# A change to a kernel

A Trainium2 kernel in Tile for eight cores. Each change is traced through the code before it is run; then its result is given, and at the end why.

## The inputs

From the reference program:

~~~python
D_MODEL = 1024
BATCH = 1
SEQ = 1024
DEPTH = 1
D_HEAD = 64
A_WIDTH = D_MODEL // 4
B_HEADS = (D_MODEL // 2) // D_HEAD
B_WIDTH = B_HEADS * D_HEAD
C_WIDTH = D_MODEL // 4
D_MIX = A_WIDTH + B_WIDTH + C_WIDTH
SPLIT_SIZES = (A_WIDTH, A_WIDTH, A_WIDTH,
               B_WIDTH, B_WIDTH, B_WIDTH,
               C_WIDTH, C_WIDTH)
IN_COLS = sum(SPLIT_SIZES)
DILATED_BRANCHES = ((128, 1), (512, 4), (2048, 16))
BLK = 128
NUM_BUCKETS = 32
MAX_DISTANCE = 2048
SHORT_CONV = 3
CONFORMER_CONV = 31
FFN_CONV = 3
D_FF = ((8 * D_MODEL // 3 + 127) // 128) * 128
EPS = 1e-6
NEG = -1e30
kernel_name = 'hybrid_shortconv_dilatedattn_conformer_trunk'
_drawn_inputs = setup_float32
def setup_float32(seed: int = 0) -> dict:
    key = jax.random.key(0)
    ks = jax.random.split(key, 20)
    f32 = jnp.float32
    def nrm(k, shape, scale):
        return jax.random.normal(k, shape, f32) * scale
    return {
        'x': nrm(ks[0], (BATCH, SEQ, D_MODEL), 1.0),
        'norm_mix_g': 1.0 + nrm(ks[1], (DEPTH, D_MODEL), 0.02),
        'w_in': nrm(ks[2], (DEPTH, D_MODEL, IN_COLS), D_MODEL ** -0.5),
        'conv_a_w': nrm(ks[3], (DEPTH, SHORT_CONV, A_WIDTH), SHORT_CONV ** -0.5),
        'conv_c_w': nrm(ks[4], (DEPTH, CONFORMER_CONV, C_WIDTH), CONFORMER_CONV ** -0.5),
        'conv_c_b': nrm(ks[5], (DEPTH, C_WIDTH), 0.02),
        'ln_c_g': 1.0 + nrm(ks[6], (DEPTH, C_WIDTH), 0.02),
        'ln_c_b': nrm(ks[7], (DEPTH, C_WIDTH), 0.02),
        'out_norm_g': 1.0 + nrm(ks[8], (DEPTH, D_MIX), 0.02),
        'w_out': nrm(ks[9], (DEPTH, D_MIX, D_MODEL), D_MIX ** -0.5),
        'norm_ffn_g': 1.0 + nrm(ks[10], (DEPTH, D_MODEL), 0.02),
        'w_up': nrm(ks[11], (DEPTH, D_MODEL, 2 * D_FF), D_MODEL ** -0.5),
        'conv_f_w': nrm(ks[12], (DEPTH, FFN_CONV, 2 * D_FF), FFN_CONV ** -0.5),
        'w_down': nrm(ks[13], (DEPTH, D_FF, D_MODEL), D_FF ** -0.5),
        'rel_bias': nrm(ks[14], (NUM_BUCKETS, B_HEADS), 0.5),
        'final_g': 1.0 + nrm(ks[15], (D_MODEL,), 0.02),
    }
def setup_float32(seed=0):
    import zlib
    import numpy as np
    out = dict(_drawn_inputs(seed))
    spreads = {}
    factors = {'conv_c_b': 3.675,
     'ln_c_g': 5.919,
     'ln_c_b': 7.292,
     'out_norm_g': 3.947,
     'norm_ffn_g': 5.157,
     'final_g': 2.867}
    for name, (base, spread) in spreads.items():
        noise = np.random.default_rng([zlib.crc32(name.encode()), seed]).standard_normal(out[name].shape)
        drawn = base * np.exp(spread * noise) if base else spread * noise
        out[name] = __import__('jax').numpy.asarray(drawn.astype(out[name].dtype))
    for name, factor in factors.items():
        out[name] = (out[name] * factor).astype(out[name].dtype)
    return out
def setup_inputs():
    return {k: jnp.asarray(v).astype(jnp.bfloat16) for k, v in setup_float32(0).items()}
~~~

## The kernel

This version passes the check below. Parts that the changes do not touch are left out, as marked.

~~~python
import math
import ml_dtypes
import numpy as np
import concourse.bass as bass
import concourse.tile as tile
from concourse import mybir
from concourse.libnrt import PhysicalAddress, get_dma_mask_from_physical, logical_to_physical_core_id
BF = mybir.dt.bfloat16
F32 = mybir.dt.float32
AF = mybir.ActivationFunctionType
ALU = mybir.AluOpType
AX = mybir.AxisListType
NEG = -1e30
EPS = 1e-6
S = 1024
D = 1024
DFF = 2816
L1, L3 = 383, 255
def input_shard_spec():
    return {}
def _bucket(dist):
    d = np.maximum(dist, 1).astype(np.float32)
    large = 16 + (np.log(d / np.float32(16)) / np.float32(math.log(128.0)) * np.float32(16)).astype(np.int32)
    large = np.minimum(large, 31)
    return np.where(dist < 16, dist, large)
# ... lines 26 to 32 left out
    m3 = np.arange(L3)
# ... lines 34 to 46 left out
def _consts():
    ident = np.eye(128, dtype=np.float32)
    p = np.arange(128)
    A2 = np.zeros((128, 4, 128), np.float32)
    for r in range(4):
        A2[p, r, 4 * (p % 32) + r] = 1
    A3 = np.zeros((128, 8, 128), np.float32)
    for i in range(8):
        A3[p, i, 8 * (p % 16) + i] = 1
    A2T = np.ascontiguousarray(A2.transpose(2, 1, 0))
    A3T = np.ascontiguousarray(A3.transpose(2, 1, 0))
    m2 = (p[:, None] // 32 == np.arange(4)[None]).astype(np.float32)
    m3 = (p[:, None] // 16 == np.arange(8)[None]).astype(np.float32)
    return np.concatenate(
        [ident, -ident[::-1], A2.reshape(128, -1), A3.reshape(128, -1), m2, m3, A2T.reshape(128, -1), A3T.reshape(128, -1)], axis=1
    ).astype(ml_dtypes.bfloat16)
def kernel(tc, ins, outs):
    nc = tc.nc
    out = outs[0]
    x = ins["x"][0]
    w_in = ins["w_in"][0].rearrange("(k p) n -> p k n", p=128)
    w_out = ins["w_out"][0]
# ... lines 69 to 74 left out
    cst_t = nc.inline_tensor(_consts(), name="c_cst")
# ... lines 76 to 78 left out
    scr = nc.dram_tensor("c_scr", [1, ohw], BF)
    I32 = mybir.dt.int32
    scv = nc.dram_tensor("c_scv", [S, 64], BF)
    pid = nc.sync.partition_id()
    from contextlib import ExitStack
    with ExitStack() as st:
# ... lines 85 to 88 left out
        early = early_cm.enter_context(tc.sbuf_pool(name="early", bufs=1))
        def PS(shape, dt=F32, name="ps"):
            return psum.tile(shape, dt, name=name, tag="ps")
        MS = mybir.EngineType
        ms1 = ExitStack()
        ms1.enter_context(tc.manual_schedule(engines={MS.PE, MS.Activation, MS.DVE, MS.Pool, MS.SP}))
        rb = pool.tile([33, 1], BF, name="rb")
        nc.vector.memset(rb[32:33, :], 1.0)
        xts = []
        xT = early.tile([128, 8, 32 + S], BF, name="xT")
        vec = early.tile([70, 128], BF, name="vec")
        vecb = early.tile([28, 128], BF, name="vecb")
        cfl = pool.tile([44, 3, 128], BF, name="cf")
        VO = {}
        rows = [0, 0]
        def vrow(eng, which, nm, src, n):
            t = (vec, vecb)[which]
            r = rows[which]
            eng.dma_start(out=t[r : r + n, :], in_=src)
            VO[nm] = (which, r)
            rows[which] += n
        wqkv = early.tile([128, 8, 192], BF, name="wqkv")
        oht = early.tile([33, ohw], BF, name="oht")
        idn = pool.tile([128, 256], BF, name="idn")
        cst = early.tile([128, 3084], BF, name="cst")
        nc.scalar.dma_start(out=idn[:], in_=cst_t[:, 0:256])
        nc.scalar.dma_start(out=oht[:], in_=oh_t[:, :])
        ident = idn[:, 0:128]
        nflip = idn[:, 128:256]
        A2 = cst[:, 0:512].rearrange("p (r q) -> p r q", r=4)
        A3 = cst[:, 512:1536].rearrange("p (r q) -> p r q", r=8)
        mk2 = cst[:, 1536:1540]
        mk3 = cst[:, 1540:1548]
        A2T = cst[:, 1548:2060].rearrange("p (r q) -> p r q", r=4)
        A3T = cst[:, 2060:3084].rearrange("p (r q) -> p r q", r=8)
        vrow(nc.scalar, 0, "g_mix", ins["norm_mix_g"][0].rearrange("(k p) -> k p", p=128), 8)
        vrow(nc.scalar, 0, "cc", ins["conv_c_w"][0].rearrange("j (h p) -> (j h) p", p=128), 62)
        def load_x(i):
            xt = early.tile([128, D], BF, name="xt", tag="xt", bufs=8)
            nc.sync.dma_start(out=xt[:], in_=x[128 * i : 128 * i + 128, :])
            xts.append(xt)
        load_x(0)
        nc.sync.dma_start(out=rb[0:32, :], in_=ins["rel_bias"][:, bass.ds(pid, 1)])
        for i in range(1, 6):
            load_x(i)
        def load_wqkv(j):
            nc.sync.dma_start(
                out=wqkv[:, :, 64 * j : 64 * j + 64],
                in_=w_in[:, :, bass.ds(pid * 64 + 768 + 512 * j, 64)],
            )
# ... lines 139 to 143 left out
        hmask = pool.tile([128, 1], F32, name="hmask")
        nc.sync.dma_start(out=hmask[:], in_=hm_t[bass.ds(pid, 1), :].rearrange("a p -> p a"))
        Rr = early.tile([128, 32 + S], F32, name="Rr")
        ones = pool.tile([128, 4, 128], BF, name="ones")
# ... lines 148 to 151 left out
        one1 = pool.tile([128, 1], F32, name="one1")
        nc.vector.memset(one1[:], 1.0)
        nc.gpsimd.memset(xT[:, :, 0:32], 0.0)
        nc.gpsimd.memset(Rr[:, 0:32], 0.0)
        oT = [psacc.tile([128, 512], F32, name=f"oT{i}") for i in range(2)]
        def warm(n):
            wt = PS([128, 512], name="warm")
            for _ in range(n):
                nc.tensor.matmul(wt[:], lhsT=ones[:, 3, :], rhs=ones[:].rearrange("p a b -> p (a b)"), start=True, stop=True, skip_group_check=True)
        w_c = early.tile([128, 8, 512], BF, name="w_c")
        w_a = early.tile([128, 8, 768], BF, name="w_a")
        dg = early.tile([128, 62, 128], BF, name="dg")
        P1 = early.tile([128, 8, 256], BF, name="P1")
        P2a = early.tile([128, 4, 256], BF, name="P2a")
        P2b = early.tile([128, 4, 128], BF, name="P2b")
        P3 = early.tile([128, 8, 128], BF, name="P3")
        PT = [early.tile([128, 8, 128], BF, name=f"PT{i}") for i in range(5)]
        qa = early.tile([65, S], BF, name="qa")
        ka = early.tile([65, S], BF, name="ka")
        dr = early.tile([65, 1024], BF, name="dr")
        num = early.tile([64, 1024], BF, name="num")
        Vb = []
        for b in range(3):
            vb = early.tile([128, 8, 128], BF, name=f"V{b}")
# ... lines 176 to 179 left out
        onec = pool.tile([128, 3], BF, name="onec")
# ... lines 181 to 183 left out
        gate = pool.tile([64, 2], BF, name="gate")
        ysend = pool.tile([64, 8, 130], BF, name="ysend")
        yrecv = pool.tile([128, 8, 130], BF, name="yrecv")
        nc.vector.memset(ysend[:, 0, 0:2], 0.0)
        mhalf = pool.tile([128, 4], F32, name="mhalf")
        nc.gpsimd.memset(mhalf[:], -0.5)
        cmat = pool.tile([128, 2, 128], BF, name="cmat")
        nc.gpsimd.memset(cmat[:, 1, :], -1.0 / 256)
        warm(4)
        offs = np.cumsum([0] + [a.shape[1] for a in oh])
# ... lines 194 to 197 left out
        bvt = early.tile([128, nb], BF, name="bvt")
# ... lines 199 to 201 left out
        bvec = early.tile([nb, 128], BF, name="bvec")
        nc.vector.tensor_copy(bvec[:], bq[:])
        nc.gpsimd.dma_start(out=scr[:, :].rearrange("o (b p) -> (o b) p", p=128), in_=bvec[:])
        T12 = early.tile([128, 2, 256], BF, name="T12")
        T3 = early.tile([128, 128], BF, name="T3")
        T1, T2 = T12[:, 0, :], T12[:, 1, :]
        nc.sync.dma_start(out=T12[:], in_=bass.AP(scr, 0, [[1, 128], [L1, 2], [1, 256]]))
        nc.sync.dma_start(out=T3[:], in_=bass.AP(scr, int(offs[2]), [[1, 128], [1, 128]]))
        for kk in range(2):
            nc.sync.dma_start(out=w_c[:, 4 * kk : 4 * kk + 4, :], in_=w_in[:, 4 * kk : 4 * kk + 4, 2304:2816])
        nc.sync.dma_start(out=cst[:], in_=cst_t[:, 256:3340])
        vrow(nc.sync, 1, "ca", ins["conv_a_w"][0].rearrange("j (h p) -> (j h) p", p=128), 6)
        vrow(nc.sync, 1, "cb", ins["conv_c_b"][0].rearrange("(h p) -> h p", p=128), 2)
        vrow(nc.sync, 1, "lg", ins["ln_c_g"][0].rearrange("(h p) -> h p", p=128), 2)
        vrow(nc.sync, 1, "lb", ins["ln_c_b"][0].rearrange("(h p) -> h p", p=128), 2)
        vrow(nc.sync, 1, "gob", ins["out_norm_g"][0, 256:768].rearrange("(h p) -> h p", p=128), 4)
        woa = early.tile([128, 2, D], BF, name="woa")
        wob = early.tile([128, 4, D], BF, name="wob")
        woc = early.tile([128, 2, D], BF, name="woc")
        vrow(nc.sync, 1, "goa", ins["out_norm_g"][0, 0:256].rearrange("(h p) -> h p", p=128), 2)
        vrow(nc.sync, 1, "goc", ins["out_norm_g"][0, 768:1024].rearrange("(h p) -> h p", p=128), 2)
        vrow(nc.sync, 1, "gf", ins["norm_ffn_g"][0].rearrange("(h p) -> h p", p=128), 8)
        nc.sync.dma_start(out=wob[:], in_=w_out[256:768, :].rearrange("(k p) n -> p k n", p=128))
        gfin = pool.tile([128, D], BF, name="gfin")
        wup01 = pool.tile([128, 2, 8, 2, 256], BF, name="wup01", tag="gather")
        wup = []
        def load_wup(t, c):
            for hf in range(2):
                o = hf * DFF + 256 * c
                nc.sync.dma_start(out=t[:, :, hf, :], in_=w_up[:, :, o : o + 256])
            wup.append(t)
        vecT = [pool.tile([128, 70], F32, name="vecT"), pool.tile([128, 28], F32, name="vecTb")]
        def vtrans(which):
            n = rows[which]
            vps = PS([128, n], BF, name="vps")
            nc.tensor.transpose(vps[:], (vec, vecb)[which][0:n, :], ident[0:n, 0:n])
            nc.vector.tensor_copy(vecT[which][:, 0:n], vps[:])
        def V(nm, i=0):
            w, r = VO[nm]
            return vecT[w][:, r + i : r + i + 1]
        ss = pool.tile([128, 8], F32, name="ss")
        rs = pool.tile([128, 8], F32, name="rs")
        rsb = pool.tile([128, 2, 8], BF, name="rsb")
        junk = early.tile([128, D], BF, name="junk")
        id32 = early.tile([128, 128], BF, name="id32")
        def xtile(i):
            tp = PS([128, 8, 128], BF, name="tp")
            for k in range(8):
                nc.tensor.transpose(tp[:, k, :], xts[i][:, 128 * k : 128 * k + 128], ident)
            nc.scalar.activation(junk[:], xts[i][:], AF.Square, accum_out=ss[:, i : i + 1])
            nc.vector.tensor_copy(xT[:, :, 32 + 128 * i : 160 + 128 * i], tp[:])
        def rstd(n):
            g = slice(4 * n, 4 * n + 4)
            nc.gpsimd.tensor_scalar(rs[:, g], ss[:, g], D * EPS, None, op0=ALU.add)
            nc.gpsimd.tensor_tensor(rs[:, g], rs[:, g], mhalf[:], op=ALU.pow)
            nc.gpsimd.tensor_copy(rsb[:, 0, g], rs[:, g])
            nc.gpsimd.tensor_tensor(rsb[:, 1, g], rs[:, g], rsb[:, 0, g], op=ALU.subtract)
        def rows_of_rstd(n):
            rp = PS([128, 4, 128], name="rrp")
            for j in range(4):
                for w in range(2):
                    nc.tensor.matmul(
                        rp[:, j, :],
                        lhsT=rsb[:, w, 4 * n + j : 4 * n + j + 1].to_broadcast([128, 128]),
                        rhs=id32[:],
                        start=(w == 0),
                        stop=(w == 1),
                    )
            return Rr[:, 32 + 512 * n : 544 + 512 * n], rp[:].rearrange("p j q -> p (j q)")
        zps = {}
        def zqk(n, lo=0, hi=8):
            xs = slice(32 + 512 * n, 544 + 512 * n)
            if lo == 0:
                zps[n] = PS([128, 512], name="zqk")
            for k in range(lo, hi):
                nc.tensor.matmul(zps[n][:], lhsT=wqkv[:, k, 0:128], rhs=xT[:, k, xs], start=(k == 0), stop=(k == 7))
        def zv(i):
            for k in range(8):
                nc.tensor.matmul(
                    zvp[:, i, :], lhsT=xT[:, k, 32 + 128 * i : 160 + 128 * i], rhs=wqkv[:, k, 128:192], start=(k == 0), stop=(k == 7)
                )
        def evac(n):
            sl = slice(512 * n, 512 * n + 512)
            xs = slice(32 + 512 * n, 544 + 512 * n)
            nc.vector.scalar_tensor_tensor(qa[0:64, sl], zps[n][0:64, :], -0.125, Rr[0:64, xs], op0=ALU.mult, op1=ALU.mult)
            nc.vector.tensor_tensor(ka[0:64, sl], zps[n][64:128, :], Rr[64:128, xs], op=ALU.mult)
# ... lines 288 to 291 left out
        dga = 0
        def dgs(n, eng=nc.gpsimd):
            nonlocal dga
            for i in range(dga, dga + n):
                h, j = i // 31, i % 31
                eng.tensor_scalar(dg[:, 2 * j + h, :], ident, V("cc", 2 * j + h), 0.5, op0=ALU.mult, op1=ALU.mult)
            dga += n
# ... lines 299 to 310 left out
        xtile(7)
        nc.scalar.copy(*rr0)
        dgs(10, nc.vector)
        rstd(1)
        rs32 = pool.tile([128, 8], F32, name="rs32")
# ... lines 316 to 324 left out
        for k in range(8):
            w = wqkv[:, k, 128:192]
            nc.scalar.mul(w, w, V("g_mix", k))
        zvp = PS([128, 8, 64], name="zv")
        for i in range(8):
            zv(i)
        pact = nc.scalar.partition_id() * 128
        ppool = nc.gpsimd.partition_id() * 128
        hTo = early.tile([128, 8, 160], BF, name="hTo")
        xTo = pool.tile([128, 8, 130], BF, name="xTo")
        for k in range(8):
            nc.scalar.activation(hTo[:, k, :], xT[:, k, bass.ds(pact, 160)], AF.Copy, scale=V("g_mix", k))
        for i in range(8):
            nc.scalar.mul(Vb[0][:, i, 0:64], zvp[:, i, :], rs32[:, i : i + 1])
        nc.sync.dma_start(out=scv[:, :].rearrange("(i p) c -> p i c", p=128), in_=Vb[0][:, :, 0:64])
        nc.sync.dma_start(out=woa[:], in_=w_out[0:256, :].rearrange("(k p) n -> p k n", p=128))
        nc.sync.dma_start(
            out=Vb[1][:, :, 0:64].rearrange("p (r n) c -> p r n c", r=4),
            in_=bass.AP(scv, 0, [[4 * 64, 128], [64, 4], [512 * 64, 2], [1, 64]]),
        )
        nc.sync.dma_start(out=Vb[2][:, :, 0:64], in_=scv[:, :].rearrange("(p i) c -> p i c", i=8))
        nc.sync.dma_start(out=woc[:], in_=w_out[768:1024, :].rearrange("(k p) n -> p k n", p=128))
        for kk in range(2):
            nc.sync.dma_start(out=w_a[:, 4 * kk : 4 * kk + 4, :], in_=w_in[:, 4 * kk : 4 * kk + 4, 0:768])
        nc.sync.dma_start(out=cfl[:], in_=ins["conv_f_w"][0].rearrange("j (m p) -> m j p", p=128))
        nc.sync.dma_start(out=gfin[:], in_=ins["final_g"][:].unsqueeze(0).to_broadcast([128, D]))
        for c in range(2):
            load_wup(wup01[:, c], c)
        ro = pool.tile([128, 160], BF, name="ro")
        nc.gpsimd.tensor_copy(ro[:], Rr[:, bass.ds(ppool, 160)])
        nc.gpsimd.tensor_tensor(hTo[:], hTo[:], ro[:].unsqueeze(1).to_broadcast([128, 8, 160]), op=ALU.mult)
        dgs(62 - dga)
        u = pool.tile([128, 2, 160], BF, name="u")
        def cproj(h):
            cp = PS([128, 2, 160], name="cp")
            for j in (1, 0):
                for k in range(8):
                    c = 256 * j + 128 * h
                    nc.tensor.matmul(cp[:, j, :], lhsT=w_c[:, k, c : c + 128], rhs=hTo[:, k, :], start=(k == 0), stop=(k == 7))
            th = pool.tile([128, 160], F32, name=f"sig{h}")
            nc.scalar.activation(th[:], cp[:, 1, :], AF.Tanh, scale=0.5)
            return lambda: nc.vector.scalar_tensor_tensor(u[:, h, :], th[:], 1.0, cp[:, 0, :], op0=ALU.add, op1=ALU.mult)
        asb = pool.tile([128, 2, 3, 132], BF, name="asb")
        aps = {}
        def aproj(h, js):
            if js[0] == 0:
                aps[h] = PS([128, 3, 132], name="ap")
            ap = aps[h]
            for j in js:
                c = 256 * j + 128 * h
                for k in range(8):
                    nc.tensor.matmul(ap[:, j, :], lhsT=w_a[:, k, c : c + 128], rhs=hTo[:, k, 28:160], start=(k == 0), stop=(k == 7))
            if js[-1] == 2:
                nc.scalar.copy(asb[:, h, :, :], ap[:])
# ... lines 379 to 383 left out
        nm = pool.tile([128, 24], F32, name="nm")
        m2 = nm[:, 8:16].rearrange("p (n r) -> p n r", n=2)
        def score(dst, q, k, bias):
            nc.tensor.matmul(dst, lhsT=q, rhs=k, start=True, stop=False)
            nc.tensor.matmul(dst, lhsT=nflip, rhs=bias, start=False, stop=True)
        def rmin(dst, src):
            nc.vector.tensor_reduce(dst, src, axis=AX.X, op=ALU.min)
        def ex(dst, src, c):
            nc.scalar.activation(dst, src, AF.Exp, bias=nm[:, c : c + 1], scale=-1.0)
        def qb(n):
            return q64[:, 128 * n : 128 * n + 128]
        def g1(n):
            sp = PS([128, 2, 256], name="sp")
            for j in range(2):
                score(sp[:, j, :], qb(n + j), k64[:, 128 * (n + j - 1) : 128 * (n + j + 1)], T1)
            rmin(nm[:, n : n + 2], sp[:])
            return sp
        def g1e():
            sp = PS([128, 512], name="sp")
            score(sp[:, 0:256], qb(7), k64[:, 768:1024], T1)
            score(sp[:, 256:384], qb(0), k64[:, 0:128], T1[:, 128:256])
            rmin(nm[:, 7:8], sp[:, 0:256])
            rmin(nm[:, 0:1], sp[:, 256:384])
            return sp
        def g2(rr):
            sp = PS([128, 2, 256], name="sp")
            for j in range(2):
                r = 2 * rr + j
                score(sp[:, j, :], q4[:, r, 128:256], k4[:, r, :], T2)
            rmin(m2[:, 1, 2 * rr : 2 * rr + 2], sp[:])
            for j in range(2):
                r = 2 * rr + j
                ex(P2a[:, r, :], sp[:, j, :], 12 + r)
        def g2e():
            sp = PS([128, 4, 128], name="sp")
            for r in range(4):
                score(sp[:, r, :], q4[:, r, 0:128], k4[:, r, 0:128], T2[:, 128:256])
            rmin(m2[:, 0, :], sp[:])
            for r in range(4):
                ex(P2b[:, r, :], sp[:, r, :], 8 + r)
        def g3(h):
            sp = PS([128, 4, 128], name="sp")
            for j in range(4):
                i = 4 * h + j
                score(sp[:, j, :], q8[:, i, :], k8[:, i, :], T3)
            rmin(nm[:, 16 + 4 * h : 20 + 4 * h], sp[:])
            for j in range(4):
                i = 4 * h + j
                ex(P3[:, i, :], sp[:, j, :], 16 + i)
        uc = pool.tile([128, 2, 130], BF, name="uc")
        cps = []
        def conv(h, lo, hi):
            if lo == 0:
                cps.append(PS([128, 130], name="cvp"))
            for j in range(lo, hi):
                nc.tensor.matmul(cps[h][:], lhsT=dg[:, 2 * j + h, :], rhs=u[:, h, j : j + 130], start=(j == 0), stop=(j == 30))
            if hi == 31:
                nc.scalar.activation(uc[:, h, :], cps[h][:], AF.Identity, bias=V("cb", h))
        g2(0)
        g2(1)
        g2e()
        X2 = pool.tile([128, 4, 2, 4], BF, name="X2")
# ... lines 446 to 453 left out
        X3 = pool.tile([128, 8, 8], BF, name="X3")
# ... lines 455 to 460 left out
        s1s = [g1(1), g1(3)]
        nc.scalar.copy(xTo[:], xT[:, :, bass.ds(pact + 30, 130)])
        u0 = cproj(0)
        vtrans(1)
        mpb = PS([128, 112], name="mp")
        mp, bs = mpb[:, 0:16], mpb[:, 16:112]
        for r in range(4):
            nc.tensor.matmul(mp[:, 0:8], lhsT=A2[:, r, :], rhs=X2[:, r, :, :], start=(r == 0), stop=(r == 3))
        for i in range(8):
            nc.tensor.matmul(mp[:, 8:16], lhsT=A3[:, i, :], rhs=X3[:, i, :], start=(i == 0), stop=(i == 7))
        s1s.append(g1(5))
        s1s.append(g1e())
        mj = pool.tile([128, 8], BF, name="mj")
        nc.vector.tensor_copy(mj[:], mp[:, 0:8])
        nc.vector.tensor_tensor(mj[:], mp[:, 8:16], mj[:], op=ALU.min)
        u0()
        conv(0, 0, 14)
        nc.vector.tensor_tensor(mj[:], mj[:], nm[:, 0:8], op=ALU.min)
        nc.vector.tensor_copy(nm[:, 0:8], mj[:])
        def ex1(lo, hi):
            for n in range(lo, hi):
                ex(P1[:, n, :], s1s[(n - 1) // 2][:, (n - 1) % 2, :], n)
        ex(P1[:, 0, 128:256], s1s[3][:, 256:384], 0)
        ex1(1, 4)
        for r in range(4):
            nc.tensor.matmul(bs[:, 8 * r : 8 * r + 8], lhsT=A2T[:, r, :], rhs=mj[:], start=True, stop=True)
        for i in range(8):
            nc.tensor.matmul(bs[:, 32 + 8 * i : 40 + 8 * i], lhsT=A3T[:, i, :], rhs=mj[:], start=True, stop=True)
        wt = pool.tile([128, 24], F32, name="wt")
        bx = pool.tile([128, 96], F32, name="bx")
# ... lines 491 to 511 left out
        def pv(bank, dst, v, p, last=False):
            nc.tensor.matmul(dst, lhsT=v, rhs=p, start=first[bank], stop=last, skip_group_check=True)
            first[bank] = False
        o4 = [t[:].rearrange("p (s r) -> p r s", r=4) for t in oT]
        o8 = [t[:].rearrange("p (s r) -> p r s", r=8) for t in oT]
        def wscale(t, c):
            nc.vector.tensor_scalar(t, t, wt[:, c : c + 1], None, op0=ALU.mult)
        def tr(g, blocks, eng):
            tp = PS([128, 8, 128], BF, name="ptp")
            for i, b in enumerate(blocks):
                nc.tensor.transpose(tp[:, i, :], b, ident)
            n = len(blocks)
            (nc.vector.tensor_copy if eng else nc.scalar.copy)(PT[g][:, 0:n, :], tp[:, 0:n, :])
        b1 = [(n, j) for n in range(8) for j in range(2) if n + j]
        def pv1(g, bl):
            for i, (n, j) in enumerate(bl):
                pv(n // 4, oT[n // 4][:, 128 * (n % 4) : 128 * (n % 4) + 128], Vb[0][:, n - 1 + j, :], PT[g][:, i, :], last=(n % 4 == 3 and j == 1))
        u1 = cproj(1)
        for r in range(4):
            wscale(P2a[:, r, :], 12 + r)
        tr(2, [P2a[:, r, 128 * j : 128 * j + 128] for r in range(4) for j in range(2)], 1)
        for i in range(8):
# ... lines 534 to 542 left out
        for bk in range(2):
            for i in range(8):
                pv(bk, o8[bk][:, i, :], Vb[2][:, i, :], PT[4][:, i, 64 * bk : 64 * bk + 64])
        tr(1, [P1[:, n, 128 * j : 128 * j + 128] for n, j in b1[7:]], 0)
        for r in range(4):
            pv(0, o4[0][:, r, :], Vb[1][:, 2 * r, :], PT[3][:, r, :])
        u1()
        pv1(0, b1[:7])
        conv(0, 14, 24)
        pv1(1, b1[7:])
        def wobg(eng, h):
            if eng is nc.scalar:
                eng.mul(wob[:, h, :], wob[:, h, :], V("gob", h))
            else:
                eng.tensor_scalar(wob[:, h, :], wob[:, h, :], V("gob", h), None, op0=ALU.mult)
        for h in range(2):
            wobg(nc.gpsimd, h)
        goch = pool.tile([128, 2], F32, name="goch")
        lbh = pool.tile([128, 2], F32, name="lbh")
# ... lines 562 to 565 left out
        ya = pool.tile([128, 2, 130], BF, name="ya")
        yaf = pool.tile([128, 2, 130], F32, name="yaf")
        ah = pool.tile([128, 2, 132], F32, name="ah")
        ta = [pool.tile([128, 130], F32, name=f"ta{h}") for h in range(2)]
        def apath(h):
            nc.gpsimd.tensor_tensor(ah[:, h, :], asb[:, h, 2, :], asb[:, h, 0, :], op=ALU.mult)
            nc.vector.tensor_scalar(ta[h][:], ah[:, h, 0:130], V("ca", h), None, op0=ALU.mult)
            for j in (1, 2):
                nc.vector.scalar_tensor_tensor(ta[h][:], ah[:, h, j : j + 130], V("ca", 2 * j + h), ta[h][:], op0=ALU.mult, op1=ALU.add)
            nc.vector.tensor_tensor(yaf[:, h, :], asb[:, h, 1, 2:132], ta[h][:], op=ALU.mult)
        mid = pool.tile([2, 2], BF, name="mid")
        nc.vector.tensor_scalar(mid[:], ident[0:2, 0:2], hmask[0:2, :], None, op0=ALU.mult)
        nc.vector.tensor_scalar(gfin[:], gfin[:], 32.0, None, op0=ALU.mult)
        def row_rstd(nm, sq, n, col, po, halo=None):
            st_ = po[:, 140:142]
            for c, t in ((0, 2), (1, 0)):
                for h in range(n):
                    nc.tensor.matmul(st_[:, c : c + 1], lhsT=sq[:, h, t : t + 128], rhs=onec[:, col : col + 1], start=(h == 0), stop=(h == n - 1))
            yield
            r_ = pool.tile([128, 2], BF, name=nm + "r")
            sb_ = pool.tile([128, 2], F32, name=nm + "b")
            nc.scalar.activation(sb_[:], st_, AF.Copy, bias=EPS)
            nc.gpsimd.tensor_tensor(r_[:], sb_[:], mhalf[:, 0:2], op=ALU.pow)
            yield
            nc.tensor.matmul(po[:, 2:130], lhsT=r_[:, 0:1].to_broadcast([128, 128]), rhs=ident, start=True, stop=True)
            nc.tensor.matmul(po[:, 0:2], lhsT=r_[0:2, 1:2].to_broadcast([2, 128]), rhs=halo if halo is not None else ident[0:2, 0:2], start=True, stop=True)
            yield po[:, 0:130]
        def cpath():
# ... lines 594 to 597 left out
            sq2 = pool.tile([128, 2, 130], BF, name="sq2")
            nc.scalar.activation(sq2[:], cen[:], AF.Square)
            dc = pool.tile([128, 2, 130], F32, name="dc")
# ... lines 601 to 608 left out
            du = pool.tile([128, 2, 130], F32, name="du")
            nc.vector.tensor_tensor(du[:], dc[:], rc.unsqueeze(1).to_broadcast([128, 2, 130]), op=ALU.mult)
            ec = pool.tile([128, 2, 130], F32, name="ec")
# ... lines 612 to 616 left out
            sqc = pool.tile([128, 2, 130], BF, name="sqc")
# ... lines 618 to 627 left out
        yc = pool.tile([128, 2, 130], BF, name="yc")
        cgen = cpath()
        rdb = pool.tile([128, 8], BF, name="rden")
        dps = PS([128, 8], name="dps")
        nc.vector.tensor_copy(dr[64:65, 0:512], oT[0][64:65, :])
        nc.scalar.copy(dr[64:65, 512:1024], oT[1][64:65, :])
        nc.scalar.copy(num[:, 0:512], oT[0][0:64, :])
        nc.scalar.copy(num[:, 512:1024], oT[1][0:64, :])
        conv(0, 24, 31)
        conv(1, 0, 6)
        for bk in range(2):
            for j in range(4):
                n = 4 * bk + j
                nc.tensor.matmul(dps[:, n : n + 1], lhsT=dr[64:65, 128 * n : 128 * n + 128], rhs=ones[64:65, 3, 0:1], start=True, stop=True)
        with nc.allow_low_precision("the product is rounded to bf16"):
            nc.vector.reciprocal(rdb[:], dps[:])
        conv(1, 6, 14)
# ... lines 645 to 661 left out
        misc = [psacc.tile([128, 512], F32, name=f"oT{i}") for i in range(2)]
        def mslices(m0):
            nm = min(3, 8 - m0)
            return nm, slice(m0, m0 + nm), [slice(128 * m, 128 * m + 128) for m in range(m0, m0 + nm)]
        x2b = pool.tile([128, 8, 130], F32, name="x2p")
        x2T = pool.tile([128, 8, 130], BF, name="x2T")
        sqf = pool.tile([128, 8, 130], BF, name="sqf")
        xg = pool.tile([128, 8, 130], BF, name="xg")
        rbn = pool.tile([128, 130], F32, name="rbn")
        sqb = pool.tile([128, 4, 130], BF, name="sqb")
        sq3 = pool.tile([128, 2, 130], BF, name="sq3")
        cfT = pool.tile([128, 3, 44], F32, name="cfT")
        opb = {}
        def outb(m0):
            nm, mt, mc = mslices(m0)
            op = opb[m0] = PS([128, nm, 130], name="op")
            for j in range(nm):
                for h in range(4):
                    nc.tensor.matmul(op[:, j, :], lhsT=wob[:, h, mc[j]], rhs=yrecv[:, 2 * h, :], start=(h == 0), stop=(h == 3))
        rbg = row_rstd("rb", sqb, 4, 1, misc[0][:, 256:512])
        ra = row_rstd("ra", sq3, 2, 0, misc[1][:, 256:512])
        conv(1, 14, 31)
        for h in range(2, 4):
            wobg(nc.scalar, h)
# ... lines 686 to 694 left out
        for j in range(3):
            nc.tensor.transpose(cfps[:, j, 0:44], cfl[:, j, :], ident[0:44, 0:44])
        warm(2)
        nc.vector.tensor_copy(yrecv[64:128, 0:8:2, :], yrecv[0:64, 1:8:2, :])
# ... lines 699 to 708 left out
        nc.scalar.activation(sq3[:], yaf[:], AF.Square)
# ... lines 710 to 715 left out
        for h in range(2):
            nc.vector.scalar_tensor_tensor(ya[:, h, :], yaf[:, h, :], V("goa", h), rap, op0=ALU.mult, op1=ALU.mult)
        for m0 in (0, 3, 6):
            nm, mt, mc = mslices(m0)
# ... lines 720 to 735 left out
                    nc.vector.tensor_scalar(xg[:, m0 + j, :], x2T[:, m0 + j, :], V("gf", m0 + j), None, op0=ALU.mult)
        early_cm.close()
        late = st.enter_context(tc.sbuf_pool(name="late", bufs=1, reuse_waits="tile"))
        for c in range(2, 11):
            t = late.tile([128, 8, 2, 256], BF, name=f"wup{c}")
            if c == 4:
# ... lines 742 to 744 left out
        for c in range(11):
            t = late.tile([128, 2, D], BF, name=f"wdn{c}")
            nc.sync.dma_start(out=t[:], in_=w_down[:, 2 * c : 2 * c + 2, :])
            wdn.append(t)
        h2T = pool.tile([128, 8, 130], BF, name="h2T")
        rfs = pool.tile([128, 130], F32, name="rfs_sb")
        gT = late.tile([128, 22, 128], BF, name="gT")
        wk = st.enter_context(tc.sbuf_pool(name="wk", bufs=4))
        def upmm(m, src):
            up = PS([128, 2, 130], name="up")
            for j in range(2):
                for k in range(8):
                    nc.tensor.matmul(up[:, j, :], lhsT=wup[m // 2][:, k, j, 128 * (m % 2) : 128 * (m % 2) + 128], rhs=src[:, k, :], start=(k == 0), stop=(k == 7))
            return up
# ... lines 759 to 761 left out
        NE = 3
# ... lines 763 to 769 left out
        dn = [psacc.tile([128, 512], F32, name=f"oT{i}") for i in range(2)]
# ... lines 771 to 773 left out
        def down(m, hs=(0, 1)):
            for h in hs:
                nc.tensor.matmul(
                    dn[h][:],
                    lhsT=gT[:, m, :],
                    rhs=wdn[m // 2][:, m % 2, 512 * h : 512 * h + 512],
                    start=False,
                    stop=(m == 21),
                    skip_group_check=True,
                )
        for m in range(22):
            if m < NE:
                up = wk.tile([128, 2, 130], F32, name="upn", tag="upn", bufs=3)
# ... lines 787 to 801 left out
            for j in range(2):
                ci = 22 * j + m
                t = wk.tile([128, 128], F32, name=f"t{j}", tag=f"t{j}")
# ... lines 805 to 810 left out
            sg = wk.tile([128, 128], F32, name="sg", tag="sg")
# ... lines 812 to 821 left out
        fs = pool.tile([128, 4], F32, name="fs")
        jk = late.tile([128, 512], BF, name="jk")
# ... lines 824 to 829 left out
        NP = 4
        W = D // NP
        hs = [slice(W * h, W * h + W) for h in range(NP)]
        obs = []
        for h in range(NP):
            ob = late.tile([128, W], BF, name=f"ob{h}")
# ... lines 836 to 838 left out
        oall = pool.tile([128, 8, D], BF, name="oall", tag="gather")
# ... lines 840 to 867 left out
~~~

## The check

Each version is built for the chip and then run in the instruction-level simulator with its race detector on. The run must end, and the outputs must be finite and agree with the reference within bounds. A version can fail by a data race, a semaphore race, a deadlock, NaN or inf, wrong values, a read of memory that it has not written, or a refusal by the build. The simulator fills memory that was never written with NaN and refuses most reads of bytes that still belong to an earlier tile. Tile gives a tile its slot at its first write; tiles of one tag take their slots in the order in which the code first writes them, while other ready work may be reordered; a deadlock over slots is found when the kernel is built.

## Change 1, to the kernel above

~~~diff
--- before.py
+++ after.py
@@ -47,18 +47,12 @@
 def _consts():
     ident = np.eye(128, dtype=np.float32)
     p = np.arange(128)
-    A2 = np.zeros((128, 4, 128), np.float32)
-    for r in range(4):
-        A2[p, r, 4 * (p % 32) + r] = 1
-    A3 = np.zeros((128, 8, 128), np.float32)
-    for i in range(8):
-        A3[p, i, 8 * (p % 16) + i] = 1
-    A2T = np.ascontiguousarray(A2.transpose(2, 1, 0))
-    A3T = np.ascontiguousarray(A3.transpose(2, 1, 0))
+    i32 = (p[:, None] % 32 == np.arange(32)[None]).astype(np.float32)
+    i16 = (p[:, None] % 16 == np.arange(16)[None]).astype(np.float32)
     m2 = (p[:, None] // 32 == np.arange(4)[None]).astype(np.float32)
     m3 = (p[:, None] // 16 == np.arange(8)[None]).astype(np.float32)
     return np.concatenate(
-        [ident, -ident[::-1], A2.reshape(128, -1), A3.reshape(128, -1), m2, m3, A2T.reshape(128, -1), A3T.reshape(128, -1)], axis=1
+        [ident, -ident[::-1], i32, i16, m2, m3], axis=1
     ).astype(ml_dtypes.bfloat16)
 def kernel(tc, ins, outs):
     nc = tc.nc
@@ -109,27 +103,25 @@
             rows[which] += n
         wqkv = early.tile([128, 8, 192], BF, name="wqkv")
         oht = early.tile([33, ohw], BF, name="oht")
-        idn = pool.tile([128, 256], BF, name="idn")
-        cst = early.tile([128, 3084], BF, name="cst")
-        nc.scalar.dma_start(out=idn[:], in_=cst_t[:, 0:256])
+        idn = pool.tile([128, 316], BF, name="idn")
+        A23 = early.tile([128, 1552], BF, name="A23")
+        nc.scalar.dma_start(out=idn[:], in_=cst_t[:, :])
         nc.scalar.dma_start(out=oht[:], in_=oh_t[:, :])
         ident = idn[:, 0:128]
         nflip = idn[:, 128:256]
-        A2 = cst[:, 0:512].rearrange("p (r q) -> p r q", r=4)
-        A3 = cst[:, 512:1536].rearrange("p (r q) -> p r q", r=8)
-        mk2 = cst[:, 1536:1540]
-        mk3 = cst[:, 1540:1548]
-        A2T = cst[:, 1548:2060].rearrange("p (r q) -> p r q", r=4)
-        A3T = cst[:, 2060:3084].rearrange("p (r q) -> p r q", r=8)
+        i32, i16, mk2, mk3 = idn[:, 256:288], idn[:, 288:304], idn[:, 304:308], idn[:, 308:316]
+        A2 = A23[:, 0:512].rearrange("p (r q) -> p r q", r=4)
+        A3 = A23[:, 512:1536].rearrange("p (r q) -> p r q", r=8)
         vrow(nc.scalar, 0, "g_mix", ins["norm_mix_g"][0].rearrange("(k p) -> k p", p=128), 8)
         vrow(nc.scalar, 0, "cc", ins["conv_c_w"][0].rearrange("j (h p) -> (j h) p", p=128), 62)
         def load_x(i):
             xt = early.tile([128, D], BF, name="xt", tag="xt", bufs=8)
             nc.sync.dma_start(out=xt[:], in_=x[128 * i : 128 * i + 128, :])
             xts.append(xt)
-        load_x(0)
+        for i in range(3):
+            load_x(i)
         nc.sync.dma_start(out=rb[0:32, :], in_=ins["rel_bias"][:, bass.ds(pid, 1)])
-        for i in range(1, 6):
+        for i in range(3, 6):
             load_x(i)
         def load_wqkv(j):
             nc.sync.dma_start(
@@ -151,6 +143,7 @@
         nc.vector.memset(ones[:, 2, :], 1.0 / 1024)
         one1 = pool.tile([128, 1], F32, name="one1")
         nc.vector.memset(one1[:], 1.0)
+        nc.vector.memset(A23[:], 0.0)
         nc.gpsimd.memset(xT[:, :, 0:32], 0.0)
         nc.gpsimd.memset(Rr[:, 0:32], 0.0)
         oT = [psacc.tile([128, 512], F32, name=f"oT{i}") for i in range(2)]
@@ -205,24 +198,25 @@
         T12 = early.tile([128, 2, 256], BF, name="T12")
         T3 = early.tile([128, 128], BF, name="T3")
         T1, T2 = T12[:, 0, :], T12[:, 1, :]
-        nc.sync.dma_start(out=T12[:], in_=bass.AP(scr, 0, [[1, 128], [L1, 2], [1, 256]]))
-        nc.sync.dma_start(out=T3[:], in_=bass.AP(scr, int(offs[2]), [[1, 128], [1, 128]]))
-        for kk in range(2):
-            nc.sync.dma_start(out=w_c[:, 4 * kk : 4 * kk + 4, :], in_=w_in[:, 4 * kk : 4 * kk + 4, 2304:2816])
-        nc.sync.dma_start(out=cst[:], in_=cst_t[:, 256:3340])
         vrow(nc.sync, 1, "ca", ins["conv_a_w"][0].rearrange("j (h p) -> (j h) p", p=128), 6)
         vrow(nc.sync, 1, "cb", ins["conv_c_b"][0].rearrange("(h p) -> h p", p=128), 2)
         vrow(nc.sync, 1, "lg", ins["ln_c_g"][0].rearrange("(h p) -> h p", p=128), 2)
         vrow(nc.sync, 1, "lb", ins["ln_c_b"][0].rearrange("(h p) -> h p", p=128), 2)
         vrow(nc.sync, 1, "gob", ins["out_norm_g"][0, 256:768].rearrange("(h p) -> h p", p=128), 4)
+        vrow(nc.sync, 1, "goa", ins["out_norm_g"][0, 0:256].rearrange("(h p) -> h p", p=128), 2)
+        vrow(nc.sync, 1, "goc", ins["out_norm_g"][0, 768:1024].rearrange("(h p) -> h p", p=128), 2)
+        vrow(nc.sync, 1, "gf", ins["norm_ffn_g"][0].rearrange("(h p) -> h p", p=128), 8)
+        nc.sync.dma_start(out=T12[:], in_=bass.AP(scr, 0, [[1, 128], [L1, 2], [1, 256]]))
+        nc.sync.dma_start(out=T3[:], in_=bass.AP(scr, int(offs[2]), [[1, 128], [1, 128]]))
+        for kk in range(2):
+            nc.sync.dma_start(out=w_c[:, 4 * kk : 4 * kk + 4, :], in_=w_in[:, 4 * kk : 4 * kk + 4, 2304:2816])
         woa = early.tile([128, 2, D], BF, name="woa")
         wob = early.tile([128, 4, D], BF, name="wob")
         woc = early.tile([128, 2, D], BF, name="woc")
-        vrow(nc.sync, 1, "goa", ins["out_norm_g"][0, 0:256].rearrange("(h p) -> h p", p=128), 2)
-        vrow(nc.sync, 1, "goc", ins["out_norm_g"][0, 768:1024].rearrange("(h p) -> h p", p=128), 2)
-        vrow(nc.sync, 1, "gf", ins["norm_ffn_g"][0].rearrange("(h p) -> h p", p=128), 8)
         nc.sync.dma_start(out=wob[:], in_=w_out[256:768, :].rearrange("(k p) n -> p k n", p=128))
+        nc.sync.dma_start(out=woa[:], in_=w_out[0:256, :].rearrange("(k p) n -> p k n", p=128))
         gfin = pool.tile([128, D], BF, name="gfin")
+        gfr = early.tile([1, D], BF, name="gfr")
         wup01 = pool.tile([128, 2, 8, 2, 256], BF, name="wup01", tag="gather")
         wup = []
         def load_wup(t, c):
@@ -310,7 +304,12 @@
         xtile(6)
         xtile(7)
         nc.scalar.copy(*rr0)
-        dgs(10, nc.vector)
+        for lo, n, w, src in ((0, 4, 4, i32), (512, 8, 8, i16)):
+            nc.vector.tensor_copy(
+                A23[:, lo : lo + 129 * n].rearrange("p (r c) -> p r c", c=129)[:, :, 0:128:w],
+                src.unsqueeze(1).to_broadcast([128, n, 128 // w]),
+            )
+        dgs(8, nc.vector)
         rstd(1)
         rs32 = pool.tile([128, 8], F32, name="rs32")
         nc.gpsimd.tensor_scalar(rs32[:], rs[:], 32.0, None, op0=ALU.mult)
@@ -326,30 +325,20 @@
             w = wqkv[:, k, 128:192]
             nc.scalar.mul(w, w, V("g_mix", k))
         zvp = PS([128, 8, 64], name="zv")
-        for i in range(8):
+        def vevac(lo, hi):
+            nc.vector.tensor_tensor(
+                Vb[0][:, lo:hi, 0:64], zvp[:, lo:hi, :], rs32[:, lo:hi].unsqueeze(2).to_broadcast([128, hi - lo, 64]), op=ALU.mult
+            )
+        for i in range(4):
             zv(i)
+        vevac(0, 4)
         pact = nc.scalar.partition_id() * 128
+        pdve = nc.vector.partition_id() * 128
         ppool = nc.gpsimd.partition_id() * 128
         hTo = early.tile([128, 8, 160], BF, name="hTo")
         xTo = pool.tile([128, 8, 130], BF, name="xTo")
         for k in range(8):
             nc.scalar.activation(hTo[:, k, :], xT[:, k, bass.ds(pact, 160)], AF.Copy, scale=V("g_mix", k))
-        for i in range(8):
-            nc.scalar.mul(Vb[0][:, i, 0:64], zvp[:, i, :], rs32[:, i : i + 1])
-        nc.sync.dma_start(out=scv[:, :].rearrange("(i p) c -> p i c", p=128), in_=Vb[0][:, :, 0:64])
-        nc.sync.dma_start(out=woa[:], in_=w_out[0:256, :].rearrange("(k p) n -> p k n", p=128))
-        nc.sync.dma_start(
-            out=Vb[1][:, :, 0:64].rearrange("p (r n) c -> p r n c", r=4),
-            in_=bass.AP(scv, 0, [[4 * 64, 128], [64, 4], [512 * 64, 2], [1, 64]]),
-        )
-        nc.sync.dma_start(out=Vb[2][:, :, 0:64], in_=scv[:, :].rearrange("(p i) c -> p i c", i=8))
-        nc.sync.dma_start(out=woc[:], in_=w_out[768:1024, :].rearrange("(k p) n -> p k n", p=128))
-        for kk in range(2):
-            nc.sync.dma_start(out=w_a[:, 4 * kk : 4 * kk + 4, :], in_=w_in[:, 4 * kk : 4 * kk + 4, 0:768])
-        nc.sync.dma_start(out=cfl[:], in_=ins["conv_f_w"][0].rearrange("j (m p) -> m j p", p=128))
-        nc.sync.dma_start(out=gfin[:], in_=ins["final_g"][:].unsqueeze(0).to_broadcast([128, D]))
-        for c in range(2):
-            load_wup(wup01[:, c], c)
         ro = pool.tile([128, 160], BF, name="ro")
         nc.gpsimd.tensor_copy(ro[:], Rr[:, bass.ds(ppool, 160)])
         nc.gpsimd.tensor_tensor(hTo[:], hTo[:], ro[:].unsqueeze(1).to_broadcast([128, 8, 160]), op=ALU.mult)
@@ -440,8 +429,28 @@
             if hi == 31:
                 nc.scalar.activation(uc[:, h, :], cps[h][:], AF.Identity, bias=V("cb", h))
         g2(0)
+        for i in range(4, 6):
+            zv(i)
         g2(1)
+        for i in range(6, 8):
+            zv(i)
         g2e()
+        vevac(4, 8)
+        nc.sync.dma_start(out=scv[:, :].rearrange("(i p) c -> p i c", p=128), in_=Vb[0][:, :, 0:64])
+        nc.sync.dma_start(out=woc[:], in_=w_out[768:1024, :].rearrange("(k p) n -> p k n", p=128))
+        nc.sync.dma_start(
+            out=Vb[1][:, :, 0:64].rearrange("p (r n) c -> p r n c", r=4),
+            in_=bass.AP(scv, 0, [[4 * 64, 128], [64, 4], [512 * 64, 2], [1, 64]]),
+        )
+        nc.sync.dma_start(out=Vb[2][:, :, 0:64], in_=scv[:, :].rearrange("(p i) c -> p i c", i=8))
+        for kk in range(2):
+            nc.sync.dma_start(out=w_a[:, 4 * kk : 4 * kk + 4, :], in_=w_in[:, 4 * kk : 4 * kk + 4, 0:768])
+        nc.sync.dma_start(out=cfl[:], in_=ins["conv_f_w"][0].rearrange("j (m p) -> m j p", p=128))
+        nc.sync.dma_start(out=gfr[:], in_=ins["final_g"][:].unsqueeze(0))
+        for c in range(2):
+            load_wup(wup01[:, c], c)
+        mpb = PS([128, 112], name="mp")
+        mp, bs = mpb[:, 0:16], mpb[:, 16:112]
         X2 = pool.tile([128, 4, 2, 4], BF, name="X2")
         nc.vector.tensor_tensor(
             X2[:],
@@ -458,23 +467,24 @@
             mk3.unsqueeze(1).to_broadcast([128, 8, 8]),
             op=ALU.mult,
         )
+        def wobg(eng, h):
+            if eng is nc.scalar:
+                eng.mul(wob[:, h, :], wob[:, h, :], V("gob", h))
+            else:
+                eng.tensor_scalar(wob[:, h, :], wob[:, h, :], V("gob", h), None, op0=ALU.mult)
         s1s = [g1(1), g1(3)]
-        nc.scalar.copy(xTo[:], xT[:, :, bass.ds(pact + 30, 130)])
+        s1s.append(g1(5))
+        s1s.append(g1e())
         u0 = cproj(0)
         vtrans(1)
-        mpb = PS([128, 112], name="mp")
-        mp, bs = mpb[:, 0:16], mpb[:, 16:112]
         for r in range(4):
             nc.tensor.matmul(mp[:, 0:8], lhsT=A2[:, r, :], rhs=X2[:, r, :, :], start=(r == 0), stop=(r == 3))
         for i in range(8):
             nc.tensor.matmul(mp[:, 8:16], lhsT=A3[:, i, :], rhs=X3[:, i, :], start=(i == 0), stop=(i == 7))
-        s1s.append(g1(5))
-        s1s.append(g1e())
+        wobg(nc.scalar, 2)
         mj = pool.tile([128, 8], BF, name="mj")
         nc.vector.tensor_copy(mj[:], mp[:, 0:8])
         nc.vector.tensor_tensor(mj[:], mp[:, 8:16], mj[:], op=ALU.min)
-        u0()
-        conv(0, 0, 14)
         nc.vector.tensor_tensor(mj[:], mj[:], nm[:, 0:8], op=ALU.min)
         nc.vector.tensor_copy(nm[:, 0:8], mj[:])
         def ex1(lo, hi):
@@ -482,10 +492,11 @@
                 ex(P1[:, n, :], s1s[(n - 1) // 2][:, (n - 1) % 2, :], n)
         ex(P1[:, 0, 128:256], s1s[3][:, 256:384], 0)
         ex1(1, 4)
+        u1 = cproj(1)
         for r in range(4):
-            nc.tensor.matmul(bs[:, 8 * r : 8 * r + 8], lhsT=A2T[:, r, :], rhs=mj[:], start=True, stop=True)
+            nc.tensor.matmul(bs[:, 8 * r : 8 * r + 8], lhsT=ident[:, r:128:4].unsqueeze(1).to_broadcast([128, 4, 32]), rhs=mj[:], start=True, stop=True)
         for i in range(8):
-            nc.tensor.matmul(bs[:, 32 + 8 * i : 40 + 8 * i], lhsT=A3T[:, i, :], rhs=mj[:], start=True, stop=True)
+            nc.tensor.matmul(bs[:, 32 + 8 * i : 40 + 8 * i], lhsT=ident[:, i:128:8].unsqueeze(1).to_broadcast([128, 8, 16]), rhs=mj[:], start=True, stop=True)
         wt = pool.tile([128, 24], F32, name="wt")
         bx = pool.tile([128, 96], F32, name="bx")
         nc.vector.tensor_tensor(
@@ -526,10 +537,11 @@
         def pv1(g, bl):
             for i, (n, j) in enumerate(bl):
                 pv(n // 4, oT[n // 4][:, 128 * (n % 4) : 128 * (n % 4) + 128], Vb[0][:, n - 1 + j, :], PT[g][:, i, :], last=(n % 4 == 3 and j == 1))
-        u1 = cproj(1)
+        u0()
+        conv(0, 0, 14)
         for r in range(4):
             wscale(P2a[:, r, :], 12 + r)
-        tr(2, [P2a[:, r, 128 * j : 128 * j + 128] for r in range(4) for j in range(2)], 1)
+        tr(2, [P2a[:, r, 128 * j : 128 * j + 128] for r in range(4) for j in range(2)], 0)
         for i in range(8):
             wscale(P3[:, i, :], 16 + i)
         tr(4, [P3[:, i, :] for i in range(8)], 1)
@@ -543,18 +555,12 @@
         for bk in range(2):
             for i in range(8):
                 pv(bk, o8[bk][:, i, :], Vb[2][:, i, :], PT[4][:, i, 64 * bk : 64 * bk + 64])
-        tr(1, [P1[:, n, 128 * j : 128 * j + 128] for n, j in b1[7:]], 0)
+        tr(1, [P1[:, n, 128 * j : 128 * j + 128] for n, j in b1[7:]], 1)
         for r in range(4):
             pv(0, o4[0][:, r, :], Vb[1][:, 2 * r, :], PT[3][:, r, :])
         u1()
         pv1(0, b1[:7])
-        conv(0, 14, 24)
         pv1(1, b1[7:])
-        def wobg(eng, h):
-            if eng is nc.scalar:
-                eng.mul(wob[:, h, :], wob[:, h, :], V("gob", h))
-            else:
-                eng.tensor_scalar(wob[:, h, :], wob[:, h, :], V("gob", h), None, op0=ALU.mult)
         for h in range(2):
             wobg(nc.gpsimd, h)
         goch = pool.tile([128, 2], F32, name="goch")
@@ -575,7 +581,6 @@
             nc.vector.tensor_tensor(yaf[:, h, :], asb[:, h, 1, 2:132], ta[h][:], op=ALU.mult)
         mid = pool.tile([2, 2], BF, name="mid")
         nc.vector.tensor_scalar(mid[:], ident[0:2, 0:2], hmask[0:2, :], None, op0=ALU.mult)
-        nc.vector.tensor_scalar(gfin[:], gfin[:], 32.0, None, op0=ALU.mult)
         def row_rstd(nm, sq, n, col, po, halo=None):
             st_ = po[:, 140:142]
             for c, t in ((0, 2), (1, 0)):
@@ -633,15 +638,16 @@
         nc.scalar.copy(dr[64:65, 512:1024], oT[1][64:65, :])
         nc.scalar.copy(num[:, 0:512], oT[0][0:64, :])
         nc.scalar.copy(num[:, 512:1024], oT[1][0:64, :])
-        conv(0, 24, 31)
-        conv(1, 0, 6)
+        conv(0, 14, 29)
+        nc.vector.tensor_copy(xTo[:], xT[:, :, bass.ds(pdve + 30, 130)])
         for bk in range(2):
             for j in range(4):
                 n = 4 * bk + j
                 nc.tensor.matmul(dps[:, n : n + 1], lhsT=dr[64:65, 128 * n : 128 * n + 128], rhs=ones[64:65, 3, 0:1], start=True, stop=True)
         with nc.allow_low_precision("the product is rounded to bf16"):
             nc.vector.reciprocal(rdb[:], dps[:])
-        conv(1, 6, 14)
+        conv(0, 29, 31)
+        conv(1, 0, 8)
         for bk in range(2):
             rps = PS([64, 4, 128], name="rps")
             for j in range(4):
@@ -680,9 +686,8 @@
                     nc.tensor.matmul(op[:, j, :], lhsT=wob[:, h, mc[j]], rhs=yrecv[:, 2 * h, :], start=(h == 0), stop=(h == 3))
         rbg = row_rstd("rb", sqb, 4, 1, misc[0][:, 256:512])
         ra = row_rstd("ra", sq3, 2, 0, misc[1][:, 256:512])
-        conv(1, 14, 31)
-        for h in range(2, 4):
-            wobg(nc.scalar, h)
+        conv(1, 8, 31)
+        wobg(nc.scalar, 3)
         next(cgen)
         aproj(0, [0, 1])
         next(cgen)
@@ -694,7 +699,10 @@
         cfps = PS([128, 3, 64], BF, name="cfps")
         for j in range(3):
             nc.tensor.transpose(cfps[:, j, 0:44], cfl[:, j, :], ident[0:44, 0:44])
-        warm(2)
+        for h in range(2):
+            gfp = PS([128, 512], name="gfp")
+            nc.tensor.matmul(gfp[:], lhsT=ones[0:1, 3, :], rhs=gfr[:, 512 * h : 512 * h + 512], start=True, stop=True)
+            nc.scalar.activation(gfin[:, 512 * h : 512 * h + 512], gfp[:], AF.Copy, scale=32.0)
         nc.vector.tensor_copy(yrecv[64:128, 0:8:2, :], yrecv[0:64, 1:8:2, :])
         next(cgen)
         nc.scalar.activation(sqb[:], yrecv[:, 0:8:2, :], AF.Square)
@@ -706,6 +714,7 @@
         next(rbg)
         next(rbg)
         outb(6)
+        warm(2)
         nc.scalar.activation(sq3[:], yaf[:], AF.Square)
         next(ra)
         next(ra)
@@ -713,6 +722,7 @@
         nc.scalar.copy(rbn[:], rb_)
         next(cgen)
         rap = next(ra)
+        warm(3)
         for h in range(2):
             nc.vector.scalar_tensor_tensor(ya[:, h, :], yaf[:, h, :], V("goa", h), rap, op0=ALU.mult, op1=ALU.mult)
         for m0 in (0, 3, 6):
@@ -738,7 +748,7 @@
         late = st.enter_context(tc.sbuf_pool(name="late", bufs=1, reuse_waits="tile"))
         for c in range(2, 11):
             t = late.tile([128, 8, 2, 256], BF, name=f"wup{c}")
-            if c == 4:
+            if c == 2:
                 nc.sync.dma_start(out=gate[:], in_=ysend[:, 1, 0:2])
             load_wup(t, c)
         wdn = []
~~~

### Trace

1. The hunks in order.
- `_consts`: A2, A3, A2T and A3T go; `i32` and `i16` come.
- `idn` grows to 316 columns; `cst` becomes `A23` [128,1552], zeroed by DVE.
- x loads, the `vecb` rows and `woa` move on the SP queue; `gfr` [1,1024] is new.
- DVE builds A23; `dgs(10)` becomes `dgs(8)`.
- V evacuation moves from ACT to DVE in two halves, with zv(4..7) between g2 calls; the scv DMAs follow.
- `wobg`, `g1(5)`, `g1e`, `u0()`, `u1 = cproj(1)`, the conv pieces and `xTo` move; tr(2) and tr(1) swap engines.
- bs matmuls read strided `ident`; gfin comes from matmuls; more `warm`; the `gate` DMA moves to c == 2.

2. Constant columns. 128+128+32+16+4+8 = 316, equal to `idn`. The views 256:288, 288:304, 304:308 and 308:316 match the concatenation order. `mk2` and `mk3` therefore keep their contents.

3. Does A23 reproduce A2 and A3? The old A2 has a one at flat position 128r + 4(p%32) + r = 129r + 4(p%32). The new copy views 0:516 as 4 by 129 and takes 0:128:4, so it writes 129r + 4q with `i32[p,q]`, one at q = p%32. r=0 covers 0..124, r=1 covers 129..253, r=3 covers 387..511. A3: 512:1544 is 8 by 129; i=0 covers 512..632, i=7 covers 1415..1535. The end 1544 lies inside 1552. All other cells come from `nc.vector.memset(A23[:], 0.0)`, and Tile orders that write before the copies. The values agree.

4. Do the bs weights equal A2T and A3T? A2T[c,r,m] is one where c = 4(m%32)+r. `ident[:, r:128:4]` has 32 columns, column q being one at c = 4q+r; broadcasting to [128,4,32] makes m = 32a+q, so m%32 = q. For r=3 the columns are 3..127, 32 of them. The i=7 case has 7..127 by 8, 16 columns, times 8 = 128. Same matrices. Is this a legal operand? Partition is dim 0, and later dims are element steps (0 and 4, or 0 and 8), which is the operand form the Trainium skill's SBUF page gives. The passing code already feeds `to_broadcast` as `lhsT`, though two-dimensional. The count is 128, so the output is 128 partitions. Nothing printed refuses it; a small doubt remains over the builder.

5. The V path. zvp is 8*64*4 = 2048 B, one bank. zv(0..3) finish their groups, then `vevac(0, 4)` reads columns 0..255 while PE may reach zv(4). Could they collide in the bank? Tile serializes same-bank accesses of two engines within a tensor. zv(4)'s `start=True` clears bits over the bank, not data, and groups 0..3 are complete, so finished values stay. `vevac(4, 8)` follows zv(7). DVE has one PSUM input and one SBUF fp32 input, `rs32[:, lo:hi]` broadcast over 64. All eight blocks of `Vb[0]` are written before the scv store, and the scv loads stand after the store as before.

6. Slots of tag `ps`. The pool's size is left out; psacc holds two one-bank tiles, so at most six remain. zvp now lives across g2(0), g2(1) and g2e: at most four tiles, and vevac(4,8) frees it without later PE work. Then g1(1), g1(3), g1(5), g1e, cp0 and vps make six. `mpb` is called early but takes its slot at its first matmul, after `vtrans(1)`; vps is released by its DVE copy. Live: four score tiles, cp0, mp.

7. `u1 = cproj(1)` then needs a seventh: does it deadlock, since cp0 is not freed until `u0()` later? ACT can free g1(1) through ex n=1 and n=2. Those need `nm[:, 0:8]`, which DVE builds from mp and the rmins. The mp matmuls precede cproj(1) on PE. ACT before them has tanh of cp0 and `wobg(nc.scalar, 2)`, whose inputs are wob and vecT[1], both issued earlier. So a slot frees. The old order also had six live (two scores, cp0, mp, then two more scores). Would slots dealt strictly in rotation break? The old g1e would then have taken g1(1)'s slot before its exps, itself a deadlock, so allocation is from free slots. No cycle.

8. Afterwards `u0()` frees cp0 before conv(0,0,14) first writes cvp0. cp1 stays until `u1()`, cvp0 until tap 30; the ptp tiles turn over through ACT or DVE copies. tr(1) on DVE comes before `u1()`, and its transposes read P1, not u, so there is no circular wait. Lines 491 to 511 and 534 to 542 are left out; even with g1(3), g1(5) and g1e still live there, the count is 3+2+1 = 6.

9. Conv coverage: h=0 runs 0-14, 14-29, 29-31; h=1 runs 0-8, 8-31. Each has taps 0..30 once, start at 0, stop at 30. `u[:,0]` is written before conv(0,0,14), `u[:,1]` before conv(1,0,8). dg: 8 on DVE, and `dgs(62 - dga)` builds whatever is then still missing; total 62.

10. vecb rows: 6+2+2+2+4+2+2+8 = 28, same sequence as before; all loads precede vtrans(1). wobg indices: gpsimd 0,1; scalar 2 and 3. Each is scaled once, and `wobg` is defined before its first call.

11. xTo: `pdve + 30`, 130 wide; core 0 covers 30..159, core 7 covers 926..1055, and xT has 1056 columns. xT is still alive in `early`. Its consumer is in left-out lines; the residual loop follows the new write.

12. gfin: `gfr` is DMA-written before use. K=1, output 512 fp32, one bank, h=0 and h=1. `ones[:, 3, :]` must be 1.0; its memset is left out, but the passing code uses it to move denominators through `dps`, consistent with one. ACT multiplies by 32, exact in bf16, and the old multiply is removed, so no double scaling. gfr is read before `early_cm.close()`.

13. gfp and warm slots: gfp is freed by ACT copies. `warm` tiles need no reader. At warm(2): op0, op3, op6, one or two cpath tiles, then warm fits in six if cfps has been copied. cpath and that copy are left out, so this is not settled; the old code had comparable pressure.

14. gate at c == 2 reads ysend, which no later SP load feeds; wup2 onward serves only upmm. SP cannot block itself. Space: pool +120 B; early loses 6168 and gains 3104 + 2048, net -1016 B.

15. No fault follows from the printed lines. The riskiest new access is cp1's slot while cp0 is held, closed by `ex1(1, 4)`, whose inputs precede cproj(1). Residual risk lies in the three-dimensional stationary operand and the unseen slot holders near warm(2). The forecast is a pass.

Verdict before the run: it passes the check (chance of passing: 83 in 100).

### Result

The version was refused by the build.

~~~text
AssertionError: matmul: the stationary operand (lhsT) lowers to [[316, 128], [0, 4], [4, 32]], which must be a [K, M] pattern with exactly one free dimension (got 3 dims including the partition dim); slice or rearrange lhsT so its free dims merge (the compiler back end: "RHS AP can only have one free dimension")
~~~

## Trying a fix

Step 4 left this doubt open. [316, 128] is the partition dimension of `idn`; [0, 4] and [4, 32] are the free dimensions of `ident[:, r:128:4].unsqueeze(1).to_broadcast([128, 4, 32])`. Steps 0 and 4 cannot merge, nor can 0 and 8 in the 16-column sibling. Materialized matrices can replace both.

~~~diff
--- before.py
+++ after.py
@@ -310,4 +310,9 @@
                 src.unsqueeze(1).to_broadcast([128, n, 128 // w]),
             )
+        for n, t in ((4, PT[3]), (8, PT[4])):
+            nc.vector.tensor_copy(
+                t[:, 0:n, :].rearrange("p r (a q) -> p r a q", a=n),
+                ident.rearrange("p (q r) -> p r q", r=n).unsqueeze(2).to_broadcast([128, n, n, 128 // n]),
+            )
         dgs(8, nc.vector)
         rstd(1)
@@ -495,7 +500,7 @@
         u1 = cproj(1)
         for r in range(4):
-            nc.tensor.matmul(bs[:, 8 * r : 8 * r + 8], lhsT=ident[:, r:128:4].unsqueeze(1).to_broadcast([128, 4, 32]), rhs=mj[:], start=True, stop=True)
+            nc.tensor.matmul(bs[:, 8 * r : 8 * r + 8], lhsT=PT[3][:, r, :], rhs=mj[:], start=True, stop=True)
         for i in range(8):
-            nc.tensor.matmul(bs[:, 32 + 8 * i : 40 + 8 * i], lhsT=ident[:, i:128:8].unsqueeze(1).to_broadcast([128, 8, 16]), rhs=mj[:], start=True, stop=True)
+            nc.tensor.matmul(bs[:, 32 + 8 * i : 40 + 8 * i], lhsT=PT[4][:, i, :], rhs=mj[:], start=True, stop=True)
         wt = pool.tile([128, 24], F32, name="wt")
         bx = pool.tile([128, 96], F32, name="bx")
~~~

Each `lhsT` is now one contiguous run of 128 columns with the same ones as before. `PT[3]` and `PT[4]` hold the matrices until the later `tr` copies overwrite them, which Tile orders after the matmuls, so no space is added. New risks are the four-dimensional broadcast copy and an unseen early use of `PT`. The unseen `ps` holders near `gfp` and `warm` remain the larger doubt; a pass is still more likely. Chance of passing: 77 in 100.

The patched version passed the check.

The run confirms that the `bs` matmuls build with `lhsT` from `PT[3]` and `PT[4]` and that the values hold; the patched version was not run on a chip. The patch cures the fault. It gives up reading `ident` directly: two DVE copies stand before `dgs(8, nc.vector)`, and `PT` carries the matrices until `tr` overwrites it. Separate `early` tiles could hold them instead, for more space. The other hunks passed only together.

## Why change 1 failed

The rule that decides the case comes from the assertion: the stationary operand must be a [K, M] pattern whose free dims merge into one. Two pairs whose inner step is not 0 merge when the outer step equals the inner step times the inner count, here 4*32 = 128 for the first view and 8*16 = 128 for its sibling; a broadcast makes the outer step 0. Before the change, `A2T[:, r, :]` and `A3T[:, i, :]` were single runs of 128 columns.

On a chip. The build refuses this version, so no program exists and nothing reaches a chip.

The trace in hindsight. Step 4 went wrong. It proved the values equal, then asked "Is this a legal operand?" and answered from the SBUF page's general operand form, adding "The passing code already feeds `to_broadcast` as `lhsT`, though two-dimensional". That difference was the decision. The existing `rsb[...].to_broadcast([128, 128])` needs one free pair of step 0, whereas the new view needs two pairs that do not merge. Writing out the pairs from the printed slice would have shown this. "Nothing printed refuses it" closed the step on the absence of a rule.

Step 6 gives six as an upper bound for `ps`, and steps 7, 8 and 13 use six as the size. The pool's definition is left out, but step 7's count of six live tiles in the passing order supports that size if DVE keeps the code's order, in which `u0()` follows the reads of `g1e`'s tile. Step 14's space sum is right, and the patched version adds no tile to it. Step 15 ranked cp1's slot as the riskiest access and left the stationary operand as residual risk; the build refused the operand, and the patched version passed with cp1's order unchanged.

To carry over. When a matmul's `lhsT` becomes a sliced and broadcast view, write out its [step, count] pairs and check that the free ones merge into a single pair; equal values do not make the stationary operand legal.
